# A change to a kernel

A Trainium2 kernel in Tile for eight cores. Each change is traced through the code before it is run; then its result is given, and at the end why.

## The inputs

From the reference program:

~~~python
D_MODEL = 1024
BATCH = 1
SEQ = 256
DEPTH = 2
GRID_W = 64
CTX_LEN = 256
MIX_W = D_MODEL // 2
N_BRANCH = 4
CHUNK = 128
GMLP_GROUPS = 4
GMLP_GD = MIX_W // GMLP_GROUPS
CONV_W = 31
MLSTM_HEADS = 4
MLSTM_DH = MIX_W // MLSTM_HEADS
QK_CONV = 3
POOL_WINDOWS = (2, 4, 8, 16)
POOL_GD = MIX_W // len(POOL_WINDOWS)
D_FF = 128 * ((8 * D_MODEL // 3 + 127) // 128)
ALPHA = (2 * DEPTH) ** 0.25
BETA = (8 * DEPTH) ** -0.25
LN_EPS = 1e-6
FFN_RES = 0.5
OFF_A = 0
OFF_B = OFF_A + 2 * MIX_W
OFF_C = OFF_B + 2 * MIX_W
OFF_C_GATES = OFF_C + 3 * MIX_W
OFF_C_O = OFF_C_GATES + 4 * MLSTM_HEADS
OFF_D = OFF_C_O + MIX_W
OFF_G = OFF_D + MIX_W
IN_COLS = OFF_G + N_BRANCH * D_MODEL
kernel_name = "hybrid_gated_branch_dit_trunk"
~~~

The reference program's inputs, by name, type and shape, before any split over the cores:

~~~text
x: bfloat16 [1, 256, 1024]
c: bfloat16 [1, 1024]
ctx: bfloat16 [1, 256, 1024]
c_ctx: bfloat16 [1024]
w_ada: bfloat16 [2, 1024, 9216]
b_ada: bfloat16 [2, 9216]
ln_g: bfloat16 [2, 3, 1024]
ln_b: bfloat16 [2, 3, 1024]
ffn_w_in: bfloat16 [2, 2, 1024, 5632]
ffn_w_out: bfloat16 [2, 2, 2816, 1024]
w_in: bfloat16 [2, 1024, 8720]
b_in: bfloat16 [2, 8720]
gmlp_ln_g: bfloat16 [2, 512]
gmlp_ln_b: bfloat16 [2, 512]
gmlp_ws: bfloat16 [2, 4, 128, 128]
gmlp_bs: bfloat16 [2, 4, 128]
conv_w: bfloat16 [2, 31, 512]
conv_b: bfloat16 [2, 512]
conv_ln_g: bfloat16 [2, 512]
conv_ln_b: bfloat16 [2, 512]
qk_conv_w: bfloat16 [2, 3, 1024]
mlstm_ln_g: bfloat16 [2, 512]
pool_w: bfloat16 [2, 4, 128, 128]
pool_scale: bfloat16 [2, 512]
w_branch: bfloat16 [2, 4, 512, 1024]
w_out: bfloat16 [2, 1024, 1024]
~~~

## The kernel

This version passes the check below. Parts that the changes do not touch are left out, as marked.

~~~python
import math
import ml_dtypes
import numpy as np
import concourse.bass as bass
import concourse.tile as tile
from concourse import mybir
D = 1024
NT = 256
KT = 8
FF = 352
MW = 512
WINDOWS = (2, 4, 8, 16)
ALPHA = 4.0 ** 0.25
EPS = 1e-6
OFF_A, OFF_B, OFF_C, OFF_GATES, OFF_CO, OFF_D, OFF_G = 0, 1024, 2048, 3584, 3600, 4112, 4624
BF, F32, I32 = mybir.dt.bfloat16, mybir.dt.float32, mybir.dt.int32
ACT = mybir.ActivationFunctionType
OP = mybir.AluOpType
GROUPS = [list(range(8))]
AXES = ("core_a", "core_b", "hbm")
BIG = 1e30
DEPTH = 4
def input_shard_spec():
    return {
        "x": (None, AXES, None),
        "ctx": (None, AXES, None),
        "ffn_w_out": (None, None, AXES, None),
        "w_branch": (None, None, None, AXES),
        "w_out": (None, AXES, None),
    }
def _pos_tables():
    quarter = D // 4
    t = np.arange(NT)
    r = (t // 64).astype(np.float32)
    col = (t % 64).astype(np.float32)
    freqs = np.exp(np.float32(-math.log(10000.0)) * np.arange(quarter, dtype=np.float32) / np.float32(quarter))
    er, ec = r[:, None] * freqs, col[:, None] * freqs
    pe = np.concatenate([np.sin(er), np.cos(er), np.sin(ec), np.cos(ec)], axis=-1).astype(np.float32)
    return np.ascontiguousarray(pe.reshape(8, 32, KT, 128).transpose(0, 3, 2, 1)).reshape(8, 128, 256)
def _core_tables():
# ... lines 41 to 45 left out
    for c in range(8):
# ... lines 47 to 49 left out
        for j in range(128):
            tt = hf * 128 + j
            a, b = max(tt - lo, 0), min(tt + hi + 1, NT)
            for q in range(a, b):
                o = q - hf * 128
                row = o if 0 <= o < 128 else (128 + o + 32 if o < 0 else 160 + o - 128)
                band[c, row, j] += 1.0
            band[c, j, j] -= b - a
# ... lines 58 to 63 left out
    fmisc = np.concatenate([inv, flags], axis=2)
    return band, fmisc, mask
def kernel(tc: tile.TileContext, ins: dict, outs: list) -> None:
    nc = tc.nc
    V, S, T = nc.vector, nc.scalar, nc.tensor
# ... lines 69 to 81 left out
    sel[0, 256] = 1.0
    sel[32, 257] = 1.0
    sel_d = nc.inline_tensor(sel, name="c_sel")
    from contextlib import ExitStack
    with ExitStack() as es:
        cp = es.enter_context(tc.sbuf_pool(name="const", bufs=1))
        wp = es.enter_context(tc.sbuf_pool(name="wts", bufs=2))
        ap = es.enter_context(tc.sbuf_pool(name="act", bufs=1))
        pp = es.enter_context(tc.psum_pool(name="ps", bufs=8))
        def ps(shape, dt=F32):
            return pp.tile(shape, dt, name="ps", tag="ps")
        def dma(out, in_):
            return nc.sync.dma_start(out=out, in_=in_)
        chain = []
        SYNC = mybir.DependencyInfo(mybir.DependencyClass.Sync, mybir.DependencyReason.DATA)
        def wdma(out, in_):
            i = nc.sync.dma_start(out=out, in_=in_)
            if len(chain) >= DEPTH:
                tc.add_manual_dep(i.ins, chain[-DEPTH], SYNC, reason="load window")
            chain.append(i.ins.name)
            return i
        def stage(nm):
            return nc.named_scope(nm)
        crow = cp.tile([16, 128], BF, name="crow")
        dma(crow[0:8, :], ins["c"][0, :].rearrange("(k p) -> k p", p=128))
        dma(crow[8:16, :], ins["c_ctx"][:].rearrange("(k p) -> k p", p=128))
        identf = cp.tile([128, 128], F32, name="identf")
        dma(identf[:], identf_d[:, :])
        ident = cp.tile([128, 128], BF, name="ident")
        V.tensor_copy(ident[:], identf[:])
        ada_w, ada_b = {}, {}
        def load_ada(l, s):
            w = wp.tile([128, KT, 384], BF, name="ada", tag="ada", bufs=2)
            for q in range(4):
                wdma(w[:, 2 * q:2 * q + 2, :], ins["w_ada"][l, 256 * q:256 * q + 256, bass.ds(pid * 384 + s * 3072, 384)].rearrange("(k p) c -> p k c", p=128))
            b = wp.tile([1, 384], BF, name="adab", tag="adab", bufs=2)
            dma(b[:], ins["b_ada"][l:l + 1, bass.ds(pid * 384 + s * 3072, 384)])
            ada_w[l, s], ada_b[l, s] = w, b
        load_ada(0, 0)
        xin = {}
        for st, nm in (("c", "ctx"), ("x", "x")):
            xt = ap.tile([32, 1024], BF, name="xin", tag="hs" + st)
            dma(xt[:], ins[nm][0, :, :])
            xin[st] = xt
        pe = ap.tile([128, 256], F32, name="pe", tag="xn")
        dma(pe[:], pe_d[bass.ds(pid, 1), :, :].rearrange("o p f -> p (o f)"))
        ffw = {}
        def load_ffn(l, f):
            wi = wp.tile([128, KT, 2, FF], BF, name="ffi", tag="ffi")
            for h in range(2):
                for q in range(4):
                    wdma(wi[:, 2 * q:2 * q + 2, h, :],
                         ins["ffn_w_in"][l, f, 256 * q:256 * q + 256, bass.ds(pid * FF + h * 2816, FF)].rearrange("(k p) c -> p k c", p=128))
            wo = wp.tile([128, 3, 1024], BF, name="ffo", tag="ffo")
            for q in range(2):
                wdma(wo[:, q, :], ins["ffn_w_out"][l, f, 128 * q:128 * q + 128, :])
            wdma(wo[0:96, 2, :], ins["ffn_w_out"][l, f, 256:352, :])
            ffw[l, f] = (wi, wo)
        load_ffn(0, 0)
        ones_b = cp.tile([128, 512], BF, name="ones_b")
        V.memset(ones_b[:], 1.0)
        ones_f = cp.tile([128, 128], F32, name="ones_f")
        V.memset(ones_f[:], 1.0)
        mean_b = cp.tile([128, 128], BF, name="mean_b")
        V.memset(mean_b[:], 1.0 / 1024)
        zrow = cp.tile([33, 256], F32, name="zrow")
        V.memset(zrow[:], 0.0)
        sel_t = cp.tile([128, 258], F32, name="sel_t")
        dma(sel_t[:], sel_d[:, :])
        lnrow = cp.tile([96, 128], BF, name="lnrow")
        dma(lnrow[0:48, :], ins["ln_g"][:, :, :].rearrange("l s (t p) -> (l s t) p", p=128))
        dma(lnrow[48:96, :], ins["ln_b"][:, :, :].rearrange("l s (t p) -> (l s t) p", p=128))
        lnt = cp.tile([128, 2, 2, 3, 8], F32, name="lnt")
        lna = cp.tile([128, 2, 2, 3, 8], F32, name="lna")
# ... lines 156 to 159 left out
        band = cp.tile([128, 2, 128], BF, name="band")
        fmisc = cp.tile([128, 130], F32, name="fmisc")
        maskt = cp.tile([128, 512], BF, name="maskt")
# ... lines 163 to 166 left out
        th = ap.tile([128, 16], F32, name="cth", tag="cth", bufs=1)
        S.activation(th[:], pt[:], ACT.Tanh, scale=0.5)
        cx = ap.tile([128, 16], F32, name="cx", tag="cx", bufs=1)
        V.scalar_tensor_tensor(cx[:], th[:], 1.0, pt[:], OP.add, OP.mult)
        scond = cp.tile([128, KT, 2], BF, name="scond")
        V.tensor_scalar(scond[:].rearrange("p k s -> p s k"), cx[:].rearrange("p (s k) -> p s k", s=2), 0.5, None, OP.mult)
        SI = {"x": 0, "c": 1}
        coll_n = [0]
        def collect(out_ap, in_ap, stream, **pat):
            with tc.collective(replica_groups=GROUPS, shared_outs=[out_ap], sems=1, stream=stream) as cc:
                inc = cc.remote_dma_broadcast_einops(out_ap, in_ap, remote_sem=cc.sems[0], **pat)
                cc.wait_inc(cc.sems[0], inc, acquire=[out_ap])
        mods = {}
        gvec = {}
        def make_mods(batch, nm):
            n = len(batch)
            send = cp.tile([128, n * 6], F32, name="msend" + nm)
# ... lines 184 to 191 left out
            recv = cp.tile([128, 8, n * 6], F32, name="mrecv" + nm)
            collect(recv[:], send[:], "m", repeat="R p f -> S p R f")
            for bi, (l, s) in enumerate(batch):
                m = cp.tile([128, 2, 24], F32, name=f"mods{l}{s}")
                V.tensor_copy(m[:].rearrange("p s (r i) -> p r i s", r=8), recv[:, :, bi * 6:bi * 6 + 6].rearrange("p r (i s) -> p r i s", s=2))
                mods[l, s] = m
                gv = cp.tile([128, 2, 8], F32, name=f"gv{l}{s}")
# ... lines 199 to 203 left out
        def make_aff(l, s, l2, s2):
            m = mods[l2, s2]
            g1 = cp.tile([128, 2, 8], F32, name=f"G1{l}{s}")
            b1 = cp.tile([128, 2, 8], F32, name=f"B1{l}{s}")
            lg = lnt[:, 0, l, s, :].unsqueeze(1).broadcast_to([128, 2, 8])
            lb = lnt[:, 1, l, s, :].unsqueeze(1).broadcast_to([128, 2, 8])
            V.tensor_tensor(g1[:], m[:, :, 8:16], lg, OP.mult)
            V.tensor_tensor(b1[:], m[:, :, 8:16], lb, OP.mult)
            V.tensor_tensor(b1[:], b1[:], m[:, :, 0:8], OP.add)
            G1[l, s], B1[l, s] = g1, b1
        hT = {}
        for st in "cx":
            h = cp.tile([128, KT, 320], BF, name=f"hT{st}")
# ... lines 217 to 219 left out
        def gather_h(st, hm):
            h = hT[st]
            collect(h[:, :, 32:288], hm[:], st, repeat="R p k f -> S p k (R f)")
            return h
        ha = {}
        hcur = {}
        for st in "cx":
# ... lines 227 to 229 left out
            z = ap.tile([128, 8, 32], F32, name="z0", tag="z" + st)
# ... lines 231 to 234 left out
            hm = ap.tile([128, 8, 32], BF, name="hm", tag="hm" + st)
# ... lines 236 to 238 left out
            h_al = ap.tile([128, 8, 32], F32, name="ha", tag="ha" + st)
# ... lines 240 to 243 left out
        UC = {"k": OFF_C + 512, "v": OFF_C + 1024, "q": OFF_C, "o": OFF_CO, "u": OFF_A, "av": OFF_A + 512,
              "Ba": OFF_B, "Bg": OFF_B + 512, "D": OFF_D}
        UN = list(UC)
        RT, RB = {}, {}
        nrow = 0
        for nm, n in (("bin", 7), ("binod", 2), ("binG", 4), ("conv_b", 1), ("gmlp_bs", 1), ("gmlp_ln_g", 1), ("gmlp_ln_b", 1),
                      ("conv_ln_g", 1), ("conv_ln_b", 1), ("mlstm_ln_g", 1), ("pool_scale", 1), ("qw", 3), ("kw", 3), ("conv_w", 31)):
# ... lines 251 to 255 left out
        vrow = cp.tile([nrow, 128], BF, name="vrow")
        BINROW = {"u": ("bin", 0), "av": ("bin", 1), "Ba": ("bin", 2), "Bg": ("bin", 3), "q": ("bin", 4), "k": ("bin", 5), "v": ("bin", 6),
                  "o": ("binod", 0), "D": ("binod", 1)}
        gm = cp.tile([128, 2, 2, 128], BF, name="gm")
        wg16 = cp.tile([128, 2, KT, 16], BF, name="wg16")
        bg16 = cp.tile([1, 2, 16], BF, name="bg16")
        def load_small():
            gs = bass.ds(grp * 128, 128)
            def rows(nm, n):
                return vrow[RB[nm]:RB[nm] + 2 * n, :]
            for l in range(2):
# ... lines 267 to 286 left out
        vec = cp.tile([128, nrow], F32, name="vec")
        vh = cp.tile([128, nrow], F32, name="vh")
        def prep_vectors():
            pt = ps([128, nrow], BF)
            T.transpose(pt[:], vrow[:], ident[0:nrow, 0:nrow])
            V.tensor_copy(vec[:], pt[:])
            V.tensor_scalar(vh[:], pt[:], 0.5, None, OP.mult)
        def vcol(tab, nm, l, i=0):
            r = RT[nm, l, i]
            return tab[:, r:r + 1]
        def bcol(tab, u, l):
            nm, i = BINROW[u]
            return vcol(tab, nm, l, i)
        def add_row(out, nm, l, i, n):
            r = RT[nm, l, i]
            T.matmul(out, ident[0:nrow, r:r + 1].broadcast_to([nrow, n]), vrow[:], start=False, stop=True)
        def load_mixer_big(l):
            d = mxw[l] = {}
            w = wp.tile([128, KT, 9, 128], BF, name="wmix", tag="wmix", bufs=1)
# ... lines 306 to 309 left out
            wG = wp.tile([128, KT, 4, 128], BF, name="wG", tag="wG", bufs=1)
# ... lines 311 to 313 left out
            wb = wp.tile([128, 16, 128], BF, name="wb", tag="wb", bufs=1)
            for q in range(4):
                wdma(wb[:, 4 * q:4 * q + 4, :], ins["w_branch"][l, q, :, :].rearrange("(g p) c -> p g c", p=128))
            wo = wp.tile([128, 1024], BF, name="wo", tag="wo", bufs=1)
# ... lines 318 to 320 left out
        def prep_mixer(l):
            d = prepd[l] = {}
            dg = wp.tile([128, 37, 128], BF, name="dg", tag="dg", bufs=1)
# ... lines 324 to 328 left out
            wsT = wp.tile([128, 128], BF, name="wsT", tag="wsT")
# ... lines 330 to 334 left out
            prow = wp.tile([1, 3, 128], F32, name="prow", tag="prow", bufs=1)
# ... lines 336 to 340 left out
            Tt = wp.tile([128, 128], F32, name="Tt", tag="Tt")
            V.tensor_copy(Tt[:], pT[:])
            wg4 = wp.tile([128, KT, 4], BF, name="wg4", tag="wg4")
            V.tensor_copy(wg4[:], wg16[:, l].rearrange("p k (t h) -> p k t h", h=4)[:, :, :, bass.ds(grp, 1)].rearrange("p k t o -> p k (t o)"))
            bg4 = wp.tile([1, 4], BF, name="bg4", tag="bg4")
            V.tensor_copy(bg4[:], bg16[:, l].rearrange("p (t h) -> p t h", h=4)[:, :, bass.ds(grp, 1)].rearrange("p t o -> p (t o)"))
            d.update(dg=dg, wsT=wsT, Tt=Tt, wg4=wg4, bg4=bg4)
        def rsqrt(v, shape, tag):
            si = ap.tile(shape, I32, name="rs_i", tag="rsi" + tag)
            V.tensor_scalar(si[:], v.bitcast(I32), 1, -1, OP.logical_shift_right, OP.bitwise_xor)
            y = ap.tile(shape, I32, name="rs_y", tag="rsy" + tag)
            V.tensor_scalar_add_int(y[:], si[:], 0x5F3759DF + 1)
            cur = y[:].bitcast(F32)
            for it in range(3):
                a = ap.tile(shape, F32, name="rs_a", tag="rsa" + tag)
                V.scalar_tensor_tensor(a[:], cur, -0.5, cur, OP.mult, OP.mult)
                V.tensor_tensor(a[:], a[:], v, OP.mult)
                o = ap.tile(shape, F32, name="rs_o", tag=f"rso{it}" + tag)
                V.scalar_tensor_tensor(o[:], a[:], 1.5, cur, OP.add, OP.mult)
                cur = o[:]
            return cur
        def evac_part(yp, k, p, gv, st):
            dst = yp[:, :, k, :]
            src = p.rearrange("p (s t) -> p s t", s=8)
            g = gv[:, SI[st], k:k + 1]
            if k % 2 == 0:
                S.activation(dst, src, ACT.Copy, scale=g)
            else:
                V.tensor_scalar(dst, src, g, None, OP.mult)
        def out_and_scatter(st, lhs_list, rhs_list, gv):
            yp = ap.tile([128, 8, 8, 32], BF, name="yp", tag="yp" + st, bufs=1)
            for kk in range(4):
                p = ps([128, 2, 256])
                for j in range(2):
                    k = 2 * kk + j
                    n = len(lhs_list)
                    for i in range(n):
                        T.matmul(p[:, j, :], lhs_list[i][:, k * 128:(k + 1) * 128], rhs_list[i], start=i == 0, stop=i == n - 1)
                for j in range(2):
                    evac_part(yp, 2 * kk + j, p[:, j, :], gv, st)
            rc = ap.tile([128, 8, 256], BF, name="rc", tag="rc" + st)
            collect(rc[:], yp[:].rearrange("p s k t -> p s (k t)"), st, rearrange="R p S f -> S p R f")
            return rc
        def ffn(l, f, st):
            wi, wo = ffw[l, f]
            h = hcur[st]
            hid = ap.tile([128, 3, 256], BF, name="hid", tag="hid" + st)
            for ct in range(3):
                m = 128 if ct < 2 else 96
                p = ps([128, 2, 256])
                for gu in range(2):
                    for k in range(KT):
                        T.matmul(p[0:m, gu, :], wi[:, k, gu, ct * 128:ct * 128 + m], h[:, k, 32:288], start=k == 0, stop=k == KT - 1)
                t = ap.tile([128, 256], F32, name="ft", tag="ft", bufs=2)
                S.activation(t[0:m, :], p[0:m, 0, :], ACT.Tanh, scale=0.5)
                V.scalar_tensor_tensor(t[0:m, :], t[0:m, :], 1.0, p[0:m, 0, :], OP.add, OP.mult)
                V.scalar_tensor_tensor(hid[0:m, ct, :], t[0:m, :], 0.5, p[0:m, 1, :], OP.mult, OP.mult)
            lhs = [wo[:, 0, :], wo[:, 1, :], wo[0:96, 2, :]]
            rhs = [hid[:, 0, :], hid[:, 1, :], hid[0:96, 2, :]]
            return out_and_scatter(st, lhs, rhs, gvec[l, 0 if f == 0 else 2])
        def ln_own(l, s, st, rc, final=False):
            p = ps([128, 8, 32])
            for r in range(8):
                T.matmul(p[:].rearrange("p a b -> p (a b)"), ident[:], rc[:, r, :], start=r == 0, stop=r == 7)
            z = ap.tile([128, 8, 32], F32, name="z", tag="z" + st)
            V.tensor_tensor(z[:], p[:], ha[st][:], OP.add)
            zz = ap.tile([128, 8, 2, 32], BF, name="zz", tag="zz")
            S.activation(zz[:, :, 0, :], z[:], ACT.Copy)
            S.activation(zz[:, :, 1, :], z[:], ACT.Square)
            q = ps([128, 2, 32])
            for k in range(KT):
                T.matmul(q[:].rearrange("p a b -> p (a b)"), mean_b[:], zz[:, k, :, :].rearrange("p a b -> p (a b)"), start=k == 0, stop=k == KT - 1)
            mean = ap.tile([128, 32], F32, name="mean", tag="mean" + st)
            V.tensor_copy(mean[:], q[:, 0, :])
            var = ap.tile([128, 32], F32, name="var", tag="var" + st)
            V.scalar_tensor_tensor(var[:], mean[:], -1.0, mean[:], OP.mult, OP.mult)
            V.tensor_tensor(var[:], q[:, 1, :], var[:], OP.add)
            V.tensor_scalar(var[:], var[:], 0.0, EPS, OP.max, OP.add)
            rstd = rsqrt(var[:], [128, 32], "l" + st)
            xn = ap.tile([128, 8, 32], F32, name="xn", tag="xn")
            V.tensor_tensor(xn[:], z[:], mean[:].unsqueeze(1).broadcast_to([128, 8, 32]), OP.subtract)
            V.tensor_tensor(xn[:], xn[:], rstd.unsqueeze(1).broadcast_to([128, 8, 32]), OP.mult)
            hm = ap.tile([128, 8, 32], BF, name="hm", tag="hm" + st)
            if final:
                g1, b1 = lnt[:, 0, l, s, :], lnt[:, 1, l, s, :]
            else:
                g1, b1 = G1[l, s][:, SI[st], :], B1[l, s][:, SI[st], :]
            for k in range(KT):
                if k % 2 == 0:
                    S.activation(hm[:, k, :], xn[:, k, :], ACT.Identity, scale=g1[:, k:k + 1], bias=b1[:, k:k + 1])
                else:
                    V.tensor_scalar(hm[:, k, :], xn[:, k, :], g1[:, k:k + 1], b1[:, k:k + 1], OP.mult, OP.add)
            if final:
                return hm
            hcur[st] = gather_h(st, hm)
            h_al = ap.tile([128, 8, 32], F32, name="ha", tag="ha" + st)
            for k in range(KT):
                S.activation(h_al[:, k, :], xn[:, k, :], ACT.Identity, scale=lna[:, 0, l, s, k:k + 1], bias=lna[:, 1, l, s, k:k + 1])
            ha[st] = h_al
        rowA, rowB, rowM = {}, {}, {}
        for st in "cx":
            for dd, nm in ((rowA, "A"), (rowB, "B"), (rowM, "M")):
                dd[st] = cp.tile([33, 256], F32, name=f"row{nm}{st}")
                V.memset(dd[st][:], 0.0)
        Lr, Fr = {}, {}
        for st in "cx":
            for dd, nm in ((Lr, "L"), (Fr, "F")):
                dd[st] = cp.tile([128, 2, 33], F32, name=f"gr{nm}{st}")
                V.memset(dd[st][:], 0.0)
        vext, acol, kTt = {}, {}, {}
        for st in "cx":
            vext[st] = cp.tile([128, 2, 129], BF, name="vext" + st)
            V.memset(vext[st][:, :, 128:129], 1.0)
            acol[st] = cp.tile([128, 2, 2], F32, name="acol" + st)
            kTt[st] = cp.tile([128, 256], BF, name="kT" + st)
        kpre = {}
        for st in "cx":
            kpre[st] = cp.tile([128, 258], BF, name="kpre" + st)
            V.memset(kpre[st][:, 0:1], 0.0)
            V.memset(kpre[st][:, 257:258], 0.0)
        onecol = cp.tile([128, 1], F32, name="onecol")
        V.memset(onecol[:], 1.0)
        def silu_from(psrc, dst, tag, n):
            t = ap.tile([128, n], F32, name="sl", tag="sl" + tag)
            S.activation(t[:], psrc, ACT.Tanh, scale=0.5)
            V.scalar_tensor_tensor(dst, t[:], 1.0, psrc, OP.add, OP.mult)
        def mixer_keys(l, st, prev):
            d = {**mxw[l], **prepd[l]}
            h = hcur[st]
            gp = ps([128, 2, 4])
            for c in range(2):
                for k in range(KT):
                    T.matmul(gp[:, c, :], h[:, k, 32 + 128 * c:160 + 128 * c], d["wg4"][:, k, :], start=k == 0, stop=False)
                T.matmul(gp[:, c, :], ones_b[0:1, 0:128], d["bg4"][:], start=False, stop=True)
            lr, fr = Lr[st], Fr[st]
            V.tensor_copy(lr[:, :, 0:33:32], gp[:, :, 0:4:2])
            e = ap.tile([128, 2, 2], F32, name="ge", tag="ge" + st)
            S.activation(e[:], gp[:, :, 1:4:2], ACT.Abs)
            S.activation(e[:], e[:], ACT.Exp, scale=-1.0)
            S.activation(e[:], e[:], ACT.Ln, bias=onecol[:])
            V.scalar_tensor_tensor(fr[:, :, 0:33:32], gp[:, :, 1:4:2], 0.0, e[:], OP.min, OP.subtract)
            rp = ps([33, 2, 256])
            for c in range(2):
                T.transpose(rp[:, 0, c * 128:(c + 1) * 128], lr[:, c, :], identf[:])
                T.transpose(rp[:, 1, c * 128:(c + 1) * 128], fr[:, c, :], identf[:])
            A, B, M = rowA[st], rowB[st], rowM[st]
            bi = [0.0, 0.0] if prev is None else [rowB[prev][0:1, 255:256], rowB[prev][32:33, 0:1]]
            mi = [0.0, 0.0] if prev is None else [rowM[prev][0:1, 255:256], rowM[prev][32:33, 0:1]]
            V.tensor_tensor_scan(B[0:1, :], rp[0:1, 1, :], zrow[0:1, :], bi[0], OP.add, OP.add)
            V.tensor_tensor_scan(B[32:33, ::-1], rp[32:33, 1, ::-1], zrow[32:33, :], bi[1], OP.add, OP.add)
            V.tensor_tensor(A[:], rp[:, 0, :], B[:], OP.subtract)
            V.tensor_tensor_scan(M[0:1, :], A[0:1, :], A[0:1, :], mi[0], OP.max, OP.max)
            V.tensor_tensor_scan(M[32:33, ::-1], A[32:33, ::-1], A[32:33, ::-1], mi[1], OP.max, OP.max)
            ac = ps([128, 2, 2])
            for c in range(2):
                T.matmul(ac[:, c, :], A[:, c * 128:(c + 1) * 128], sel_t[0:33, 256:258], start=True, stop=True)
            V.tensor_copy(acol[st][:], ac[:])
            kp = ps([128, 256])
            for k in range(KT):
                T.matmul(kp[:], d["k"][:, k, :], h[:, k, 32:288], start=k == 0, stop=k == KT - 1)
            S.activation(kpre[st][:, 1:257], kp[:], ACT.Identity, bias=bcol(vec, "k", l))
            k2 = ps([128, 256])
            for j in range(3):
                T.matmul(k2[:], d["dg"][:, 34 + j, :], kpre[st][:, j:j + 256], start=j == 0, stop=j == 2)
            silu_from(k2[:], kTt[st][:], "", 256)
            vp = ps([128, 2, 128])
            for c in range(2):
                for k in range(KT):
                    T.matmul(vp[:, c, :], h[:, k, 32 + 128 * c:160 + 128 * c], d["v"][:, k, :], start=k == 0, stop=False)
                add_row(vp[:, c, :], "bin", l, 6, 128)
            S.activation(vext[st][:, :, 0:128], vp[:], ACT.Copy)
        def token_ln(src, dst, mean, rstd):
            V.tensor_scalar(dst, src, mean, rstd, OP.subtract, OP.mult)
        def mixer_own(l, st):
            d = {**mxw[l], **prepd[l]}
            h = hcur[st]
            r = {}
            hs = ap.tile([128, KT, 192], BF, name="hs", tag="hs" + st, bufs=1)
            V.tensor_copy(hs[:], h[:, :, bass.ds(hf * 128, 192)])
            hl = ap.tile([128, KT, 64], BF, name="hl", tag="hl", bufs=1)
            V.tensor_copy(hl[:].rearrange("p k (a b) -> p k a b", b=32), hs[:].rearrange("p k (a b) -> p k a b", b=32)[:, :, 0:6:5, :])
            r["hl"] = hl
            p = ps([128, 128])
            for k in range(KT):
                T.matmul(p[:], hs[:, k, 32:160], d["av"][:, k, :], start=k == 0, stop=False)
            add_row(p[:], "bin", l, 1, 128)
            stat = ap.tile([128, 4], F32, name="stat", tag="stat" + st)
            def gelu2(src, n, tag):
                x = ap.tile([128, n], F32, name="gx", tag="gx")
                V.tensor_copy(x[:], src)
                t = ap.tile([128, n], F32, name="gt", tag="gt")
                S.activation(t[:], src, ACT.Square)
                V.tensor_scalar(t[:], t[:], 0.044715, 1.0, OP.mult, OP.add)
                V.tensor_tensor(t[:], t[:], x[:], OP.mult)
                S.activation(t[:], t[:], ACT.Tanh, scale=math.sqrt(2.0 / math.pi))
                o = ap.tile([128, n], F32, name="go", tag="go" + tag)
                V.scalar_tensor_tensor(o[:], t[:], 1.0, x[:], OP.add, OP.mult)
                return o
            def stats_of(t, col):
                bs = ap.tile([128, 6], F32, name="bs", tag="bs" + st)
                V.bn_stats(bs[:], t)
                V.bn_aggr(stat[:, col:col + 2], bs[:])
                V.scalar_tensor_tensor(stat[:, col + 1:col + 2], stat[:, col:col + 1], stat[:, col:col + 1], stat[:, col + 1:col + 2], OP.mult, OP.add)
            v2 = gelu2(p[:], 128, "v" + st)
            vg = ap.tile([128, 128], F32, name="vg", tag="vg" + st)
# ... lines 546 to 550 left out
            for k in range(KT):
                T.matmul(pa[:, 1, 0:158], d["Ba"][:, k, :], hs[:, k, 17:175], start=k == 0, stop=False)
            T.matmul(pa[:, 1, 0:158], vrow[:], ident[0:nrow, RT["bin", l, 2]:RT["bin", l, 2] + 1].broadcast_to([nrow, 158]), start=False, stop=True)
            t = ap.tile([128, 158], F32, name="bt", tag="bt")
            S.activation(t[:], pa[:, 0, 0:158], ACT.Tanh, scale=0.5, bias=bcol(vh, "Bg", l))
            a = ap.tile([128, 158], BF, name="ba", tag="ba")
            V.scalar_tensor_tensor(a[:], t[:], 1.0, pa[:, 1, 0:158], OP.add, OP.mult)
            V.tensor_scalar(a[:, 0:15], a[:, 0:15], flag_l, None, OP.mult)
            V.tensor_scalar(a[:, 143:158], a[:, 143:158], flag_r, None, OP.mult)
# ... lines 560 to 563 left out
            cv = ap.tile([128, 128], F32, name="cv", tag="cv" + st)
            S.activation(cv[:], pc[:], ACT.Copy)
            stats_of(cv[:], 2)
            recv = ap.tile([128, 8, 4], F32, name="srecv", tag="srecv" + st)
# ... lines 568 to 572 left out
            ub = ap.tile([128, 128], F32, name="ub", tag="ub" + st)
            V.tensor_scalar(ub[:], p[:], bcol(vec, "u", l), None, OP.add)
            r["u2"] = gelu2(ub[:], 128, "u" + st)
            return r
        def mixer_pool(l, st, r, ysend):
            d = {**mxw[l], **prepd[l]}
# ... lines 579 to 583 left out
            for k in range(KT):
                T.matmul(p[0:64, 1, :], r["hl"][:, k, :], d["D"][:, k, :], start=k == 0, stop=False)
            add_row(p[0:64, 1, :], "binod", l, 1, 64)
            pd = ap.tile([128, 2, 128], BF, name="pd", tag="pd")
            S.activation(pd[:, 0, :], p[:, 0, :], ACT.Copy)
            S.activation(pd[0:64, 1, :], p[0:64, 1, :], ACT.Copy)
            q = ps([128, 128])
            T.matmul(q[:], pd[:, 0, :], band[:, 0, :], start=True, stop=False)
            T.matmul(q[:], pd[0:64, 1, :], band[0:64, 1, :], start=False, stop=True)
            dd = ap.tile([128, 128], BF, name="dd", tag="dd")
            V.tensor_tensor(dd[:], q[:], inv_t, OP.mult)
            o = ps([128, 128])
            T.matmul(o[:], gm[:, l, 1, :], dd[:], start=True, stop=True)
            S.activation(ysend[:, 3, :], o[:], ACT.Copy, scale=vcol(vec, "pool_scale", l))
        def mixer_after_stats(l, st, r, ysend):
            d = {**mxw[l], **prepd[l]}
            sm = ap.tile([128, 4], F32, name="sm", tag="sm" + st)
            V.tensor_reduce(sm[:].unsqueeze(2), r["srecv"][:].rearrange("p (g h) f -> p h f g", h=2)[:, bass.ds(hf, 1), :, :].rearrange("p o f g -> p (o f) g"), mybir.AxisListType.X, OP.add)
            V.tensor_scalar(sm[:], sm[:], 0.25, None, OP.mult)
            var = ap.tile([128, 2], F32, name="svar", tag="svar" + st)
            V.scalar_tensor_tensor(var[:], sm[:, 0:4:2], -1.0, sm[:, 0:4:2], OP.mult, OP.mult)
            V.tensor_tensor(var[:], var[:], sm[:, 1:4:2], OP.add)
            V.tensor_scalar(var[:], var[:], 0.0, EPS, OP.max, OP.add)
            rs = rsqrt(var[:], [128, 2], "s" + st)
            vn = ap.tile([128, 128], BF, name="vn", tag="vn")
            token_ln(r["vg"][:], vn[:], sm[:, 0:1], rs[:, 0:1])
            p = ps([128, 128])
            T.matmul(p[:], vn[:], d["wsT"][:], start=True, stop=True)
            zt = ap.tile([128, 128], F32, name="zt", tag="zt")
            V.scalar_tensor_tensor(zt[:], p[:], vcol(vh, "gmlp_ln_g", l), d["Tt"][:], OP.mult, OP.add)
            V.tensor_tensor(ysend[:, 0, :], zt[:], r["u2"][:], OP.mult)
            cn = ap.tile([128, 128], BF, name="cn", tag="cn")
            token_ln(r["cv"][:], cn[:], sm[:, 2:3], rs[:, 1:2])
            p = ps([128, 128], BF)
            T.transpose(p[:], cn[:], ident[:])
            xh = ap.tile([128, 128], F32, name="xh", tag="xh")
            V.tensor_scalar(xh[:], p[:], vcol(vh, "conv_ln_g", l), vcol(vh, "conv_ln_b", l), OP.mult, OP.add)
            t = ap.tile([128, 128], F32, name="th", tag="th")
            S.activation(t[:], xh[:], ACT.Tanh)
            V.scalar_tensor_tensor(ysend[:, 1, :], t[:], 1.0, xh[:], OP.add, OP.mult)
        def mixer_attend(l, st, r, ysend):
            d = {**mxw[l], **prepd[l]}
            hs = r["hs"]
            keys = ["c", "x"] if st == "x" else ["c"]
            nb = 2 * len(keys)
            p = ps([128, 256])
            for k in range(KT):
                T.matmul(p[:, 0:130], d["q"][:, k, :], hs[:, k, 31:161], start=k == 0, stop=k == KT - 1)
            qp = ap.tile([128, 130], BF, name="qp", tag="qp")
            S.activation(qp[:], p[:, 0:130], ACT.Identity, bias=bcol(vec, "q", l))
            V.tensor_scalar(qp[:, 0:1], qp[:, 0:1], flag_l, None, OP.mult)
            V.tensor_scalar(qp[:, 129:130], qp[:, 129:130], flag_r, None, OP.mult)
            q2 = ps([128, 128])
            for j in range(3):
                T.matmul(q2[:], d["dg"][:, 31 + j, :], qp[:, j:j + 128], start=j == 0, stop=j == 2)
            qT = ap.tile([128, 128], BF, name="qT", tag="qT")
            silu_from(q2[:], qT[:], "", 128)
            M, B = rowM[st], rowB[st]
            Mo = ap.tile([33, 128], F32, name="Mo", tag="Mo")
            V.tensor_scalar(Mo[:], M[:, bass.ds(hf * 128, 128)], -1.0, None, OP.mult)
            No = ap.tile([33, 128], F32, name="No", tag="No")
            V.scalar_tensor_tensor(No[:], B[:, bass.ds(hf * 128, 128)], -1.0, Mo[:], OP.mult, OP.add)
            np_ = ps([128, 2])
            T.matmul(np_[:], No[:], sel_t[0:33, 256:258], start=True, stop=True)
            en = ap.tile([128, 2], F32, name="en", tag="en" + st)
            V.tensor_scalar(en[:], np_[:], 80.0, None, OP.min)
            S.activation(en[:], en[:], ACT.Exp)
            E = ap.tile([128, 2, nb, 128], BF, name="E", tag="E", bufs=1)
            mb = ps([128, 4, 128])
            T.matmul(mb[:].rearrange("p a b -> p (a b)"), ident[:], maskt[:], start=True, stop=False)
            for dr in range(2):
                for j in range(2):
                    T.matmul(mb[:, 2 * dr + j, :], sel_t[0:33, dr * 128:(dr + 1) * 128], Mo[:], start=False, stop=dr == 1 and j == 1)
            if st == "x":
                mf = ps([128, 2, 128])
                for dr in range(2):
                    T.matmul(mf[:, dr, :], sel_t[0:33, dr * 128:(dr + 1) * 128], Mo[:], start=True, stop=True)
            for dr in range(2):
                for ki, key in enumerate(keys):
                    for j in range(2):
                        src = mb[:, 2 * dr + j, :] if key == st else mf[:, dr, :]
                        S.activation(E[:, dr, 2 * ki + j, :], src, ACT.Exp, bias=acol[key][:, j, dr:dr + 1])
            sp = ps([128, nb, 128])
            for ki, key in enumerate(keys):
                for j in range(2):
                    T.matmul(sp[:, 2 * ki + j, :], kTt[key][:, j * 128:(j + 1) * 128], qT[:], start=True, stop=True)
            P = ap.tile([128, 2, nb, 128], BF, name="P", tag="P", bufs=1)
            for dr in range(2):
                V.scalar_tensor_tensor(P[:, dr].rearrange("p a b -> p (a b)"), sp[:].rearrange("p a b -> p (a b)"), 0.25 * 128 ** -0.5,
                                       E[:, dr].rearrange("p a b -> p (a b)"), OP.mult, OP.mult)
            hps = ps([128, 2, 256])
            for dr in range(2):
                for ki, key in enumerate(keys):
                    for j in range(2):
                        b = 2 * ki + j
                        T.matmul(hps[:, dr, 0:129], P[:, dr, b, :], vext[key][:, j, :], start=b == 0, stop=b == nb - 1)
            den = ap.tile([128, 2], F32, name="den", tag="den" + st)
            S.activation(den[:].unsqueeze(2), hps[:, :, 128:129], ACT.Abs)
            V.tensor_tensor(den[:], den[:], en[:], OP.max)
            V.reciprocal(den[:], den[:])
            hh = ap.tile([128, 128], F32, name="hh", tag="hh")
            V.tensor_scalar(hh[:], hps[:, 0, 0:128], den[:, 0:1], None, OP.mult)
            V.scalar_tensor_tensor(hh[:], hps[:, 1, 0:128], den[:, 1:2], hh[:], OP.mult, OP.add)
            bs = ap.tile([128, 6], F32, name="hbs", tag="hbs" + st)
            V.bn_stats(bs[:], hh[:])
            mv = ap.tile([128, 2], F32, name="hmv", tag="hmv" + st)
            V.bn_aggr(mv[:], bs[:])
            var = ap.tile([128, 1], F32, name="hvar", tag="hvar" + st)
            V.tensor_scalar(var[:], mv[:, 1:2], EPS, None, OP.add)
            rs = rsqrt(var[:], [128, 1], "h" + st)
            hn = ap.tile([128, 128], BF, name="hn", tag="hn")
            token_ln(hh[:], hn[:], mv[:, 0:1], rs)
            po = ps([128, 128])
            for k in range(KT):
                T.matmul(po[:], d["o"][:, k, :], hs[:, k, 32:160], start=k == 0, stop=k == KT - 1)
            ot = ap.tile([128, 128], F32, name="ot", tag="ot")
            S.activation(ot[:], po[:], ACT.Tanh, scale=0.5, bias=bcol(vh, "o", l))
            V.tensor_scalar(ot[:], ot[:], 1.0, vcol(vh, "mlstm_ln_g", l), OP.add, OP.mult)
            pt = ps([128, 128], BF)
            T.transpose(pt[:], hn[:], ident[:])
            V.tensor_tensor(ysend[:, 2, :], pt[:], ot[:], OP.mult)
        def mixer_gates(l, st):
            d = {**mxw[l], **prepd[l]}
            h = hcur[st]
            g = ap.tile([128, 4, 256], BF, name="gates", tag="gates" + st, bufs=1)
            for i2 in range(2):
# ... lines 710 to 714 left out
                for j in range(2):
                    i = 2 * i2 + j
                    S.activation(g[:, i, :], p[:, j, :], ACT.Tanh, scale=0.5, bias=vcol(vh, "binG", l, i))
            return g
        def mixer_merge(l, st, ysend, g):
            d = mxw[l]
            ya = ap.tile([128, 8, 4, 128], BF, name="ya", tag="ya", bufs=1)
            collect(ya[:].rearrange("p r i t -> p r (i t)"), ysend[:].rearrange("p i t -> p (i t)"), st, repeat="R p f -> S p R f")
            yv = ya[:].rearrange("p (g h) i t -> p g h i t", h=2)
            acc = ap.tile([128, 4, 256], F32, name="acc", tag="acc", bufs=1)
            for i2 in range(2):
                p = ps([128, 2, 256])
                for j in range(2):
# ... lines 728 to 730 left out
                for j in range(2):
                    i = 2 * i2 + j
                    V.scalar_tensor_tensor(acc[:, i, :], g[:, i, :], 1.0, p[:, j, :], OP.add, OP.mult)
            V.tensor_tensor(acc[:, 0:2, :], acc[:, 0:2, :], acc[:, 2:4, :], OP.add)
            mg = ap.tile([128, 256], BF, name="mg", tag="mg")
            V.tensor_tensor(mg[:], acc[:, 0, :], acc[:, 1, :], OP.add)
            return out_and_scatter(st, [d["wo"][:]], [mg[:]], gvec[l, 1])
        def mixer_full(l, st, prev):
            with stage(f"K{l}{st}"):
                mixer_keys(l, st, prev)
            with stage(f"own{l}{st}"):
                r = mixer_own(l, st)
            ysend = ap.tile([128, 4, 128], BF, name="ysend", tag="ysend" + st)
            with stage(f"att{l}{st}"):
                mixer_attend(l, st, r, ysend)
            with stage(f"pool{l}{st}"):
                mixer_pool(l, st, r, ysend)
            with stage(f"sta{l}{st}"):
                mixer_after_stats(l, st, r, ysend)
            with stage(f"G{l}{st}"):
                g = mixer_gates(l, st)
            with stage(f"mrg{l}{st}"):
                return mixer_merge(l, st, ysend, g)
        def F(l, f, st):
            with stage(f"F{l}{f}{st}"):
                return ffn(l, f, st)
        def L(l, s, st, rc, **kw):
            with stage(f"L{l}{s}{st}"):
                return ln_own(l, s, st, rc, **kw)
        load_small()
        load_ada(0, 1)
        load_mixer_big(0)
        with stage("prep0"):
            prep_vectors()
            prep_mixer(0)
        rcc = F(0, 0, "c")
        with stage("modb"):
            make_mods([(0, 1)], "b")
            make_aff(0, 0, 0, 1)
# ... lines 770 to 815 left out
        ft = ap.tile([32, 1024], BF, name="fin", tag="hsx", bufs=1)
        V.tensor_copy(ft[:], pt[:].rearrange("p a b -> p (a b)"))
        fall = wp.tile([32, 8, 1024], BF, name="fall", tag="wmix", bufs=1)
# ... lines 819 to 821 left out
~~~

## The check

Each version is built for the chip and then run in the instruction-level simulator with its race detector on. The run must end, and the outputs must be finite and agree with the reference within bounds. A version can fail by a data race, a semaphore race, a deadlock, NaN or inf, wrong values, a read of memory that it has not written, or a refusal by the build. The simulator fills memory that was never written with NaN and refuses most reads of bytes that still belong to an earlier tile. Tile gives a tile its slot at its first write; tiles of one tag take their slots in the order in which the code first writes them, while other ready work may be reordered; a deadlock over slots is found when the kernel is built.

## Change 1, to the kernel above

~~~diff
--- before.py
+++ after.py
@@ -82,14 +82,15 @@
     sel[0, 256] = 1.0
     sel[32, 257] = 1.0
     sel_d = nc.inline_tensor(sel, name="c_sel")
-    from contextlib import ExitStack
+    from contextlib import ExitStack, contextmanager
     with ExitStack() as es:
         cp = es.enter_context(tc.sbuf_pool(name="const", bufs=1))
         wp = es.enter_context(tc.sbuf_pool(name="wts", bufs=2))
         ap = es.enter_context(tc.sbuf_pool(name="act", bufs=1))
-        pp = es.enter_context(tc.psum_pool(name="ps", bufs=8))
+        pp = es.enter_context(tc.psum_pool(name="ps", bufs=1))
+        cur = ["m"]
         def ps(shape, dt=F32):
-            return pp.tile(shape, dt, name="ps", tag="ps")
+            return pp.tile(shape, dt, name="ps", tag="ps" + cur[0], bufs={"c": 3, "x": 4, "m": 1}[cur[0]])
         def dma(out, in_):
             return nc.sync.dma_start(out=out, in_=in_)
         chain = []
@@ -100,8 +101,13 @@
                 tc.add_manual_dep(i.ins, chain[-DEPTH], SYNC, reason="load window")
             chain.append(i.ins.name)
             return i
+        @contextmanager
         def stage(nm):
-            return nc.named_scope(nm)
+            old = cur[0]
+            cur[0] = nm[-1] if nm[-1] in "cx" and nm[:3] != "mod" else "m"
+            with nc.named_scope(nm):
+                yield
+            cur[0] = old
         crow = cp.tile([16, 128], BF, name="crow")
         dma(crow[0:8, :], ins["c"][0, :].rearrange("(k p) -> k p", p=128))
         dma(crow[8:16, :], ins["c_ctx"][:].rearrange("(k p) -> k p", p=128))
@@ -123,7 +129,7 @@
             xt = ap.tile([32, 1024], BF, name="xin", tag="hs" + st)
             dma(xt[:], ins[nm][0, :, :])
             xin[st] = xt
-        pe = ap.tile([128, 256], F32, name="pe", tag="xn")
+        pe = ap.tile([128, 256], F32, name="pe", tag="xnx")
         dma(pe[:], pe_d[bass.ds(pid, 1), :, :].rearrange("o p f -> p (o f)"))
         ffw = {}
         def load_ffn(l, f):
@@ -391,7 +397,7 @@
                 for gu in range(2):
                     for k in range(KT):
                         T.matmul(p[0:m, gu, :], wi[:, k, gu, ct * 128:ct * 128 + m], h[:, k, 32:288], start=k == 0, stop=k == KT - 1)
-                t = ap.tile([128, 256], F32, name="ft", tag="ft", bufs=2)
+                t = ap.tile([128, 256], F32, name="ft", tag="ft" + cur[0], bufs=2)
                 S.activation(t[0:m, :], p[0:m, 0, :], ACT.Tanh, scale=0.5)
                 V.scalar_tensor_tensor(t[0:m, :], t[0:m, :], 1.0, p[0:m, 0, :], OP.add, OP.mult)
                 V.scalar_tensor_tensor(hid[0:m, ct, :], t[0:m, :], 0.5, p[0:m, 1, :], OP.mult, OP.mult)
@@ -404,7 +410,7 @@
                 T.matmul(p[:].rearrange("p a b -> p (a b)"), ident[:], rc[:, r, :], start=r == 0, stop=r == 7)
             z = ap.tile([128, 8, 32], F32, name="z", tag="z" + st)
             V.tensor_tensor(z[:], p[:], ha[st][:], OP.add)
-            zz = ap.tile([128, 8, 2, 32], BF, name="zz", tag="zz")
+            zz = ap.tile([128, 8, 2, 32], BF, name="zz", tag="zz" + cur[0])
             S.activation(zz[:, :, 0, :], z[:], ACT.Copy)
             S.activation(zz[:, :, 1, :], z[:], ACT.Square)
             q = ps([128, 2, 32])
@@ -417,7 +423,7 @@
             V.tensor_tensor(var[:], q[:, 1, :], var[:], OP.add)
             V.tensor_scalar(var[:], var[:], 0.0, EPS, OP.max, OP.add)
             rstd = rsqrt(var[:], [128, 32], "l" + st)
-            xn = ap.tile([128, 8, 32], F32, name="xn", tag="xn")
+            xn = ap.tile([128, 8, 32], F32, name="xn", tag="xn" + cur[0])
             V.tensor_tensor(xn[:], z[:], mean[:].unsqueeze(1).broadcast_to([128, 8, 32]), OP.subtract)
             V.tensor_tensor(xn[:], xn[:], rstd.unsqueeze(1).broadcast_to([128, 8, 32]), OP.mult)
             hm = ap.tile([128, 8, 32], BF, name="hm", tag="hm" + st)
@@ -461,7 +467,7 @@
         onecol = cp.tile([128, 1], F32, name="onecol")
         V.memset(onecol[:], 1.0)
         def silu_from(psrc, dst, tag, n):
-            t = ap.tile([128, n], F32, name="sl", tag="sl" + tag)
+            t = ap.tile([128, n], F32, name="sl", tag="sl" + cur[0])
             S.activation(t[:], psrc, ACT.Tanh, scale=0.5)
             V.scalar_tensor_tensor(dst, t[:], 1.0, psrc, OP.add, OP.mult)
         def mixer_keys(l, st, prev):
@@ -517,7 +523,7 @@
             r = {}
             hs = ap.tile([128, KT, 192], BF, name="hs", tag="hs" + st, bufs=1)
             V.tensor_copy(hs[:], h[:, :, bass.ds(hf * 128, 192)])
-            hl = ap.tile([128, KT, 64], BF, name="hl", tag="hl", bufs=1)
+            hl = ap.tile([128, KT, 64], BF, name="hl", tag="hl" + cur[0], bufs=1)
             V.tensor_copy(hl[:].rearrange("p k (a b) -> p k a b", b=32), hs[:].rearrange("p k (a b) -> p k a b", b=32)[:, :, 0:6:5, :])
             r["hl"] = hl
             p = ps([128, 128])
@@ -526,9 +532,9 @@
             add_row(p[:], "bin", l, 1, 128)
             stat = ap.tile([128, 4], F32, name="stat", tag="stat" + st)
             def gelu2(src, n, tag):
-                x = ap.tile([128, n], F32, name="gx", tag="gx")
+                x = ap.tile([128, n], F32, name="gx", tag="gx" + cur[0])
                 V.tensor_copy(x[:], src)
-                t = ap.tile([128, n], F32, name="gt", tag="gt")
+                t = ap.tile([128, n], F32, name="gt", tag="gt" + cur[0])
                 S.activation(t[:], src, ACT.Square)
                 V.tensor_scalar(t[:], t[:], 0.044715, 1.0, OP.mult, OP.add)
                 V.tensor_tensor(t[:], t[:], x[:], OP.mult)
@@ -551,9 +557,9 @@
             for k in range(KT):
                 T.matmul(pa[:, 1, 0:158], d["Ba"][:, k, :], hs[:, k, 17:175], start=k == 0, stop=False)
             T.matmul(pa[:, 1, 0:158], vrow[:], ident[0:nrow, RT["bin", l, 2]:RT["bin", l, 2] + 1].broadcast_to([nrow, 158]), start=False, stop=True)
-            t = ap.tile([128, 158], F32, name="bt", tag="bt")
+            t = ap.tile([128, 158], F32, name="bt", tag="bt" + cur[0])
             S.activation(t[:], pa[:, 0, 0:158], ACT.Tanh, scale=0.5, bias=bcol(vh, "Bg", l))
-            a = ap.tile([128, 158], BF, name="ba", tag="ba")
+            a = ap.tile([128, 158], BF, name="ba", tag="ba" + cur[0])
             V.scalar_tensor_tensor(a[:], t[:], 1.0, pa[:, 1, 0:158], OP.add, OP.mult)
             V.tensor_scalar(a[:, 0:15], a[:, 0:15], flag_l, None, OP.mult)
             V.tensor_scalar(a[:, 143:158], a[:, 143:158], flag_r, None, OP.mult)
@@ -584,13 +590,13 @@
             for k in range(KT):
                 T.matmul(p[0:64, 1, :], r["hl"][:, k, :], d["D"][:, k, :], start=k == 0, stop=False)
             add_row(p[0:64, 1, :], "binod", l, 1, 64)
-            pd = ap.tile([128, 2, 128], BF, name="pd", tag="pd")
+            pd = ap.tile([128, 2, 128], BF, name="pd", tag="pd" + cur[0])
             S.activation(pd[:, 0, :], p[:, 0, :], ACT.Copy)
             S.activation(pd[0:64, 1, :], p[0:64, 1, :], ACT.Copy)
             q = ps([128, 128])
             T.matmul(q[:], pd[:, 0, :], band[:, 0, :], start=True, stop=False)
             T.matmul(q[:], pd[0:64, 1, :], band[0:64, 1, :], start=False, stop=True)
-            dd = ap.tile([128, 128], BF, name="dd", tag="dd")
+            dd = ap.tile([128, 128], BF, name="dd", tag="dd" + cur[0])
             V.tensor_tensor(dd[:], q[:], inv_t, OP.mult)
             o = ps([128, 128])
             T.matmul(o[:], gm[:, l, 1, :], dd[:], start=True, stop=True)
@@ -605,20 +611,20 @@
             V.tensor_tensor(var[:], var[:], sm[:, 1:4:2], OP.add)
             V.tensor_scalar(var[:], var[:], 0.0, EPS, OP.max, OP.add)
             rs = rsqrt(var[:], [128, 2], "s" + st)
-            vn = ap.tile([128, 128], BF, name="vn", tag="vn")
+            vn = ap.tile([128, 128], BF, name="vn", tag="vn" + cur[0])
             token_ln(r["vg"][:], vn[:], sm[:, 0:1], rs[:, 0:1])
             p = ps([128, 128])
             T.matmul(p[:], vn[:], d["wsT"][:], start=True, stop=True)
-            zt = ap.tile([128, 128], F32, name="zt", tag="zt")
+            zt = ap.tile([128, 128], F32, name="zt", tag="zt" + cur[0])
             V.scalar_tensor_tensor(zt[:], p[:], vcol(vh, "gmlp_ln_g", l), d["Tt"][:], OP.mult, OP.add)
             V.tensor_tensor(ysend[:, 0, :], zt[:], r["u2"][:], OP.mult)
-            cn = ap.tile([128, 128], BF, name="cn", tag="cn")
+            cn = ap.tile([128, 128], BF, name="cn", tag="cn" + cur[0])
             token_ln(r["cv"][:], cn[:], sm[:, 2:3], rs[:, 1:2])
             p = ps([128, 128], BF)
             T.transpose(p[:], cn[:], ident[:])
-            xh = ap.tile([128, 128], F32, name="xh", tag="xh")
+            xh = ap.tile([128, 128], F32, name="xh", tag="xh" + cur[0])
             V.tensor_scalar(xh[:], p[:], vcol(vh, "conv_ln_g", l), vcol(vh, "conv_ln_b", l), OP.mult, OP.add)
-            t = ap.tile([128, 128], F32, name="th", tag="th")
+            t = ap.tile([128, 128], F32, name="th", tag="th" + cur[0])
             S.activation(t[:], xh[:], ACT.Tanh)
             V.scalar_tensor_tensor(ysend[:, 1, :], t[:], 1.0, xh[:], OP.add, OP.mult)
         def mixer_attend(l, st, r, ysend):
@@ -629,26 +635,26 @@
             p = ps([128, 256])
             for k in range(KT):
                 T.matmul(p[:, 0:130], d["q"][:, k, :], hs[:, k, 31:161], start=k == 0, stop=k == KT - 1)
-            qp = ap.tile([128, 130], BF, name="qp", tag="qp")
+            qp = ap.tile([128, 130], BF, name="qp", tag="qp" + cur[0])
             S.activation(qp[:], p[:, 0:130], ACT.Identity, bias=bcol(vec, "q", l))
             V.tensor_scalar(qp[:, 0:1], qp[:, 0:1], flag_l, None, OP.mult)
             V.tensor_scalar(qp[:, 129:130], qp[:, 129:130], flag_r, None, OP.mult)
             q2 = ps([128, 128])
             for j in range(3):
                 T.matmul(q2[:], d["dg"][:, 31 + j, :], qp[:, j:j + 128], start=j == 0, stop=j == 2)
-            qT = ap.tile([128, 128], BF, name="qT", tag="qT")
+            qT = ap.tile([128, 128], BF, name="qT", tag="qT" + cur[0])
             silu_from(q2[:], qT[:], "", 128)
             M, B = rowM[st], rowB[st]
-            Mo = ap.tile([33, 128], F32, name="Mo", tag="Mo")
+            Mo = ap.tile([33, 128], F32, name="Mo", tag="Mo" + cur[0])
             V.tensor_scalar(Mo[:], M[:, bass.ds(hf * 128, 128)], -1.0, None, OP.mult)
-            No = ap.tile([33, 128], F32, name="No", tag="No")
+            No = ap.tile([33, 128], F32, name="No", tag="No" + cur[0])
             V.scalar_tensor_tensor(No[:], B[:, bass.ds(hf * 128, 128)], -1.0, Mo[:], OP.mult, OP.add)
             np_ = ps([128, 2])
             T.matmul(np_[:], No[:], sel_t[0:33, 256:258], start=True, stop=True)
             en = ap.tile([128, 2], F32, name="en", tag="en" + st)
             V.tensor_scalar(en[:], np_[:], 80.0, None, OP.min)
             S.activation(en[:], en[:], ACT.Exp)
-            E = ap.tile([128, 2, nb, 128], BF, name="E", tag="E", bufs=1)
+            E = ap.tile([128, 2, nb, 128], BF, name="E", tag="E" + cur[0], bufs=1)
             mb = ps([128, 4, 128])
             T.matmul(mb[:].rearrange("p a b -> p (a b)"), ident[:], maskt[:], start=True, stop=False)
             for dr in range(2):
@@ -667,7 +673,7 @@
             for ki, key in enumerate(keys):
                 for j in range(2):
                     T.matmul(sp[:, 2 * ki + j, :], kTt[key][:, j * 128:(j + 1) * 128], qT[:], start=True, stop=True)
-            P = ap.tile([128, 2, nb, 128], BF, name="P", tag="P", bufs=1)
+            P = ap.tile([128, 2, nb, 128], BF, name="P", tag="P" + cur[0], bufs=1)
             for dr in range(2):
                 V.scalar_tensor_tensor(P[:, dr].rearrange("p a b -> p (a b)"), sp[:].rearrange("p a b -> p (a b)"), 0.25 * 128 ** -0.5,
                                        E[:, dr].rearrange("p a b -> p (a b)"), OP.mult, OP.mult)
@@ -681,7 +687,7 @@
             S.activation(den[:].unsqueeze(2), hps[:, :, 128:129], ACT.Abs)
             V.tensor_tensor(den[:], den[:], en[:], OP.max)
             V.reciprocal(den[:], den[:])
-            hh = ap.tile([128, 128], F32, name="hh", tag="hh")
+            hh = ap.tile([128, 128], F32, name="hh", tag="hh" + cur[0])
             V.tensor_scalar(hh[:], hps[:, 0, 0:128], den[:, 0:1], None, OP.mult)
             V.scalar_tensor_tensor(hh[:], hps[:, 1, 0:128], den[:, 1:2], hh[:], OP.mult, OP.add)
             bs = ap.tile([128, 6], F32, name="hbs", tag="hbs" + st)
@@ -691,12 +697,12 @@
             var = ap.tile([128, 1], F32, name="hvar", tag="hvar" + st)
             V.tensor_scalar(var[:], mv[:, 1:2], EPS, None, OP.add)
             rs = rsqrt(var[:], [128, 1], "h" + st)
-            hn = ap.tile([128, 128], BF, name="hn", tag="hn")
+            hn = ap.tile([128, 128], BF, name="hn", tag="hn" + cur[0])
             token_ln(hh[:], hn[:], mv[:, 0:1], rs)
             po = ps([128, 128])
             for k in range(KT):
                 T.matmul(po[:], d["o"][:, k, :], hs[:, k, 32:160], start=k == 0, stop=k == KT - 1)
-            ot = ap.tile([128, 128], F32, name="ot", tag="ot")
+            ot = ap.tile([128, 128], F32, name="ot", tag="ot" + cur[0])
             S.activation(ot[:], po[:], ACT.Tanh, scale=0.5, bias=bcol(vh, "o", l))
             V.tensor_scalar(ot[:], ot[:], 1.0, vcol(vh, "mlstm_ln_g", l), OP.add, OP.mult)
             pt = ps([128, 128], BF)
@@ -721,7 +727,7 @@
             ya = ap.tile([128, 8, 4, 128], BF, name="ya", tag="ya", bufs=1)
             collect(ya[:].rearrange("p r i t -> p r (i t)"), ysend[:].rearrange("p i t -> p (i t)"), st, repeat="R p f -> S p R f")
             yv = ya[:].rearrange("p (g h) i t -> p g h i t", h=2)
-            acc = ap.tile([128, 4, 256], F32, name="acc", tag="acc", bufs=1)
+            acc = ap.tile([128, 4, 256], F32, name="acc", tag="acc" + cur[0], bufs=1)
             for i2 in range(2):
                 p = ps([128, 2, 256])
                 for j in range(2):
@@ -732,7 +738,7 @@
                     i = 2 * i2 + j
                     V.scalar_tensor_tensor(acc[:, i, :], g[:, i, :], 1.0, p[:, j, :], OP.add, OP.mult)
             V.tensor_tensor(acc[:, 0:2, :], acc[:, 0:2, :], acc[:, 2:4, :], OP.add)
-            mg = ap.tile([128, 256], BF, name="mg", tag="mg")
+            mg = ap.tile([128, 256], BF, name="mg", tag="mg" + cur[0])
             V.tensor_tensor(mg[:], acc[:, 0, :], acc[:, 1, :], OP.add)
             return out_and_scatter(st, [d["wo"][:]], [mg[:]], gvec[l, 1])
         def mixer_full(l, st, prev):
~~~

### Trace

1. The diff, hunk by hunk.
 - `contextmanager` is imported. The PSUM pool default goes from 8 to 1, and `ps()` picks tag `psc`, `psx` or `psm` with 3, 4 or 1 bufs.
 - `stage` becomes a generator that sets `cur[0]` and restores it.
 - `pe` moves to tag `xnx`.
 - `ft` (bufs 2), `zz`, `xn`, `sl`, `hl`, `gx`, `gt`, `bt`, `ba`, `pd` and `dd` get the suffix `cur[0]`.
 - So do `vn`, `zt`, `cn`, `xh`, `th`, `qp`, `qT`, `Mo`, `No`, `E`, `P`, `hh`, `hn`, `ot`, `acc` and `mg`.
 - No shape, index, semaphore or operand changes.

2. Stage names.
 - `"K0c"`, `"own0x"` and `"F00c"` end in c or x and give that stream.
 - `"prep0"` ends in 0 and gives `m`. `"modb"` is excluded by its prefix and by its last letter, and gives `m`.
 - Does a `return` inside `with stage(...)` skip `cur[0] = old`? An ordinary return calls `__exit__` with no exception, so the generator resumes after `yield` and restores. `return ffn(l, f, st)` evaluates `ffn` before that, still under the right letter.

3. Name clash: `rsqrt` assigns `cur = y[:].bitcast(F32)`. That is a local of `rsqrt`, so the outer list survives. `evac_part`, `silu_from` and `gelu2` never rebind `cur`. `silu_from` ignores its `tag` argument now, and both callers passed `""`.

4. PSUM banks: 3 + 4 + 1 = 8 slots. The largest printed tiles, `[128, 2, 256]` and `[128, 4, 128]` in F32, are 2048 bytes, one bank each. The total is 8 banks, which fits.

5. Can three slots hang stream c in `mixer_attend`?
 - First trips: `p` takes slot 0, `q2` slot 1, `np_` slot 2.
 - Middle: `mb` needs slot 0, free after `qp` reads `p`. `sp` needs slot 1, free after `silu_from`. `hps` needs slot 2, free after `en`.
 - Last: `po` waits for the `E` activations on `mb`, and `pt` waits for the `P` products on `sp`. Neither release needs a later tile.
 - Stream x adds `mf`. With four slots, `p`, `q2`, `np_`, `mb` fill them, then `mf` reuses `p` and `sp` reuses `q2`. `mb`, `mf`, `sp` are live together, three of four, and `hps` takes `np_`'s slot. This closes.

6. `mixer_keys` on c: `gp`, `rp`, `ac`, then `kp` reuses `gp`, free after `fr` is written. `k2` reuses `rp`, whose last reader is the `A` subtraction. `vp` reuses `ac`, free after `acol`. `ln_own` holds `p` then `q`. `out_and_scatter` has four successive `p`, each drained by its own `evac_part` pair. No circular wait.

7. The single `m` slot: `prep_vectors` has one `pt`, drained by `vec` and `vh`. The PSUM tiles in `prep_mixer` and `make_mods` are left out, so whether two must live together there cannot be settled. This stays a small risk.

8. New scratch tags: each `E + cur[0]` tile is written whole, for its own `nb`, before `P` reads it. `xnx` holds `pe` and then the x `xn`. The same variable supplies writer and reader in each function, so no read moves to another tile.

9. SBUF growth. Every suffixed tag is used by both streams, provided both run `mixer_full`; the c branch `keys = ["c"]` in `mixer_attend` exists for that. The extra copy of each, per partition in bytes:
 - `xn` 1024, `ft` 2 × 1024, `zz` 1024, `sl` 1024, `hl` 1024: 6144.
 - `gx`, `gt` 1024; `bt`, `ba` about 952; `pd`, `dd` 768: 2744.
 - `vn` 256, `zt` 512, `cn` 256, `xh` 512, `th` 512: 2048.
 - `qp` 260, `qT` 256, `Mo`, `No` 1024: 1540.
 - `E`, `P` for c with nb = 2: 2 × 1024 = 2048.
 - `hh` 512, `hn` 256, `ot` 512: 1280.
 - `acc` 4096, `mg` 512: 4608.
 The sum is 20412 bytes, about 20 KiB. That is large enough to need the whole total.

10. Pool `wts`, before the change (default bufs 2): `ada` 2 × 6144 = 12288, `adab` 1536, `ffi` 2 × 11264 = 22528, `ffo` 12288, `wmix` 8·9·128·2 = 18432, `wG` 8192, `wb` 4096, `wo` 2048, `dg` 9472, `wsT` 512, `prow` 1536, `Tt` 1024, `wg4` and `bg4` 192. Sum 94144, without the hidden tiles.

11. Pool `const`:
 - `crow` to `sel_t`: 4872. `lnrow`, `lnt`, `lna`, `band`, `fmisc`, `maskt`, `scond`: about 3112.
 - Modulation tiles for six (l, s) pairs: about 3476. The two `hT`: 10240.
 - `vrow`, `gm`, `wg16`, `bg16`, `vec`, `vh`: about 2768. The six row tiles: 6144.
 - `Lr`/`Fr`, `vext`, `acol`, `kT`, `kpre`, `onecol`: about 4368.
 Sum about 34980.

12. Pool `act`, old tags:
 - `cth`/`cx` 128, `hs` 2 × 3072, `xn` 1024, `z` 2048, `hm` 1024, `ha` 2048: 12416.
 - rsqrt tags about 2304, `yp` 8192, `rc` 8192, `hid` 3072: running 34176.
 - `ft` 2048, `zz` 1024, `mean`/`var` 512, `sl` 1024, `hl` 1024, `gx`/`gt` 1024, `go` 2048, `vg` 1024, `bt`/`ba` 952, `cv` 1024, `ub` 1024, small ones about 448: running 47352.
 - pool and after-stats scratch 2944; attend scratch about 7236 with `E` and `P` at 2048 each: running 57532.
 - `gates` 4096, `ya` 8192, `acc` 4096, `mg` 512, `ysend` 2048: 76476.

13. Total before: 94144 + 34980 + 76476 = 205600 bytes. The Trainium skill's page "SBUF — State Buffer" gives 224 KiB per partition with about 208 KiB usable after the DMA-descriptor scratch, i.e. 212992. So the passing version fits with roughly 7 KiB to spare, less the hidden tiles, which agrees with its having passed.

14. Total after: 205600 + 20412 = 226012 bytes, about 13020 over 212992. Could the pools share space? All three are entered on one `ExitStack` and stay open together, and a tag keeps its own slots. Could the sum be wrong by 13 KB? Hidden tiles only raise it. If the c mixer never ran in full, most of the growth would vanish; yet `mixer_full(l, st, prev)` and the `"c"` keys branch speak for its running. If the scratch were not reserved, 229376 would leave 3364 bytes for hidden tiles; this is the remaining way through.

15. Weighing: PSUM slot order closes in all printed stages, apart from an open question over `psm`. The per-stream copies of scratch tiles take SBUF well past the usable size, on every schedule and before any simulation. The forecast is a refusal by the build for lack of SBUF space, with a slot deadlock at `psm` a distant second.

Verdict before the run: the build refuses it (chance of passing: 23 in 100).

### Result

The version was refused by the build.

~~~text
ValueError: Not enough space for pool "act" with 94.6875 kb per partition, max_allocated=0 in MemoryType.SB. There was 81.53125 kb per partition left
Pool allocated at kernel.py:89
~~~

## Trying a fix

Step 14 found the fault: pool "act" needs 94.6875 kb with 81.53125 left, 13.15625 kb (13472 bytes) too much. The suffixed scratch tags caused it. A repair must reuse slots within one stream; tiles with consecutive uses inside printed functions allow this without joining streams.

~~~diff
--- before.py
+++ after.py
@@ -392,4 +392,5 @@
             h = hcur[st]
             hid = ap.tile([128, 3, 256], BF, name="hid", tag="hid" + st)
+            t = ap.tile([128, 3, 256], F32, name="ft", tag="yp" + st, bufs=1)
             for ct in range(3):
                 m = 128 if ct < 2 else 96
@@ -398,8 +399,7 @@
                     for k in range(KT):
                         T.matmul(p[0:m, gu, :], wi[:, k, gu, ct * 128:ct * 128 + m], h[:, k, 32:288], start=k == 0, stop=k == KT - 1)
-                t = ap.tile([128, 256], F32, name="ft", tag="ft" + cur[0], bufs=2)
-                S.activation(t[0:m, :], p[0:m, 0, :], ACT.Tanh, scale=0.5)
-                V.scalar_tensor_tensor(t[0:m, :], t[0:m, :], 1.0, p[0:m, 0, :], OP.add, OP.mult)
-                V.scalar_tensor_tensor(hid[0:m, ct, :], t[0:m, :], 0.5, p[0:m, 1, :], OP.mult, OP.mult)
+                S.activation(t[0:m, ct, :], p[0:m, 0, :], ACT.Tanh, scale=0.5)
+                V.scalar_tensor_tensor(t[0:m, ct, :], t[0:m, ct, :], 1.0, p[0:m, 0, :], OP.add, OP.mult)
+                V.scalar_tensor_tensor(hid[0:m, ct, :], t[0:m, ct, :], 0.5, p[0:m, 1, :], OP.mult, OP.mult)
             lhs = [wo[:, 0, :], wo[:, 1, :], wo[0:96, 2, :]]
             rhs = [hid[:, 0, :], hid[:, 1, :], hid[0:96, 2, :]]
@@ -411,5 +411,5 @@
             z = ap.tile([128, 8, 32], F32, name="z", tag="z" + st)
             V.tensor_tensor(z[:], p[:], ha[st][:], OP.add)
-            zz = ap.tile([128, 8, 2, 32], BF, name="zz", tag="zz" + cur[0])
+            zz = ap.tile([128, 8, 2, 32], BF, name="zz", tag="xn" + cur[0])
             S.activation(zz[:, :, 0, :], z[:], ACT.Copy)
             S.activation(zz[:, :, 1, :], z[:], ACT.Square)
@@ -728,5 +728,5 @@
             collect(ya[:].rearrange("p r i t -> p r (i t)"), ysend[:].rearrange("p i t -> p (i t)"), st, repeat="R p f -> S p R f")
             yv = ya[:].rearrange("p (g h) i t -> p g h i t", h=2)
-            acc = ap.tile([128, 4, 256], F32, name="acc", tag="acc" + cur[0], bufs=1)
+            acc = ap.tile([128, 4, 256], F32, name="acc", tag="yp" + st, bufs=1)
             for i2 in range(2):
                 p = ps([128, 2, 256])
~~~

Per partition, `acc` gives back 8192 bytes, `ft` 4096 and `zz` 2048, together 14336 against the missing 13472; "act" falls to 80.6875 kb. Each shared slot's earlier tile is last used before the next is first written, so these waits point backward in code and add no cycle. The margin is 864 bytes. The single `psm` slot may still deadlock in left-out setup code, a moderate risk. Chance of passing: 72 in 100.

The patched version passed the check.

The pass confirms that 14336 bytes suffice and that neither the shared slots nor `psm` deadlock. The patch cures the fault for the check; it was not run on a chip. It adds slot waits inside a stream: `ft` and `acc` wait for the previous `yp`'s sends, and `zz` for the last `xn`. No hunk was tested alone. Reuse within one stream was a choice and not, as the try says, a must: leaving the suffix off enough tags would also free the bytes, though it would join the streams there again. `xh` could also share the slot of `zt`.

## Why change 1 failed

The deciding rule is that all open pools must fit together in a partition, each tag at its largest tile times its buffers. The message shows it broken for pool `act`, and the skill page's roughly 208 KiB usable agrees with the trace's totals. Before the change, one set of scratch tiles for both streams kept `act` about 6940 bytes inside its room.

On a chip. The build refuses this version, so no program exists and nothing reaches a chip.

The trace in hindsight. The forecast was right, by the real cause, and steps 9, 13 and 14 decided it: the estimated overflow of 13020 stands against 13472 in the message, and `act` came to 96888 against 96960.

Step 11's "about 4368" for `Lr`/`Fr`, `vext`, `acol`, `kT`, `kpre` and `onecol` is only rough: before any padding the bytes are 1056 + 1032 + 32 + 1024 + 1032 + 4 = 4180, and with each tile padded to a multiple of 32 bytes they are 4448. This does not move the verdict.

Step 7 rested on left-out lines. The patched version keeps the single `psm` slot and passes, which settles that doubt for the check. Step 14's doubts, whether the scratch is reserved and whether the c mixer runs, are closed by the message's figures.

To carry over. When a change adds tags to a pool that stays open with others, as a split of scratch tags per stream does, multiply each tag's largest tile by its buffers and add every open pool against the usable partition size.
